# A change to a kernel

A Trainium2 kernel in raw Bass. Each change is traced through the code before it is run; then its result is given, and at the end why.

## The inputs

From the reference program:

~~~python
D_MODEL = 1024
BATCH = 1
SEQ = 512
DEPTH = 4
DEC_BATCH = 1
DEC_SEQ = 32
PAST_LEN = 256
CHUNK = 64
EPS = 1e-6
NEG_INF = -1e30
MIXER_PATTERN = ('gla', 'band_attn', 'rglru')
GLA_HEADS = 4
GLA_DK = D_MODEL // 2 // GLA_HEADS
GLA_DV = D_MODEL // GLA_HEADS
GLA_GATE_RANK = 16
GLA_GATE_TAU = 16.0
GLA_IN = 2 * GLA_HEADS * GLA_DK + 2 * GLA_HEADS * GLA_DV
ATT_HEADS = 16
ATT_DH = D_MODEL // ATT_HEADS
ATT_PREV_CHUNKS = 8
ATT_BAND = ATT_PREV_CHUNKS * CHUNK
ATT_MAX_REL = 128
LRU_WIDTH = ((4 * D_MODEL // 3 + 255) // 256) * 256
LRU_BLOCKS = 16
LRU_BLOCK = LRU_WIDTH // LRU_BLOCKS
CONV_WIDTH = 4
LRU_C = 8.0
D_FF = ((8 * D_MODEL // 3 + 255) // 256) * 256
kernel_name = 'hybrid_streaming_encoder_step'
~~~

The reference program's inputs, by name, type and shape:

~~~text
x_prompt: float32 [1, 512, 1024]
x_sample: float32 [1, 32, 1024]
state_l0_gla: float32 [1, 4, 128, 256]
cache_l1_k: float32 [1, 256, 16, 64]
cache_l1_v: float32 [1, 256, 16, 64]
state_l2_h: float32 [1, 1536]
state_l2_conv: float32 [1, 3, 1536]
state_l3_gla: float32 [1, 4, 128, 256]
l0_norm_mix: float32 [1024]
l0_gla_w_in: float32 [1024, 3072]
l0_gla_w_gate_a: float32 [1024, 16]
l0_gla_w_gate_b: float32 [16, 512]
l0_gla_b_gate: float32 [512]
l0_gla_head_norm: float32 [256]
l0_gla_w_out: float32 [1024, 1024]
l0_norm_ffn: float32 [1024]
l0_ffn_w_in: float32 [1024, 5632]
l0_ffn_w_out: float32 [2816, 1024]
l1_norm_mix: float32 [1024]
l1_att_w_qkv: float32 [1024, 3072]
l1_att_rel_bias: float32 [16, 257]
l1_att_w_out: float32 [1024, 1024]
l1_norm_ffn: float32 [1024]
l1_ffn_w_in: float32 [1024, 5632]
l1_ffn_w_out: float32 [2816, 1024]
l2_norm_mix: float32 [1024]
l2_lru_w_in: float32 [1024, 3072]
l2_lru_conv_w: float32 [4, 1536]
l2_lru_conv_b: float32 [1536]
l2_lru_w_rgate: float32 [16, 96, 96]
l2_lru_b_rgate: float32 [1536]
l2_lru_w_igate: float32 [16, 96, 96]
l2_lru_b_igate: float32 [1536]
l2_lru_lambda: float32 [1536]
l2_lru_w_out: float32 [1536, 1024]
l2_norm_ffn: float32 [1024]
l2_ffn_w_in: float32 [1024, 5632]
l2_ffn_w_out: float32 [2816, 1024]
l3_norm_mix: float32 [1024]
l3_gla_w_in: float32 [1024, 3072]
l3_gla_w_gate_a: float32 [1024, 16]
l3_gla_w_gate_b: float32 [16, 512]
l3_gla_b_gate: float32 [512]
l3_gla_head_norm: float32 [256]
l3_gla_w_out: float32 [1024, 1024]
l3_norm_ffn: float32 [1024]
l3_ffn_w_in: float32 [1024, 5632]
l3_ffn_w_out: float32 [2816, 1024]
final_norm: float32 [1024]
~~~

## The kernel

This version passes the check below. Parts that the changes do not touch are left out, as marked.

~~~python
from contextlib import ExitStack
import concourse.bass as bass
from concourse import mybir
F32 = mybir.dt.float32
F32R = mybir.dt.float32r
U32 = mybir.dt.uint32
ALU = mybir.AluOpType
ACT = mybir.ActivationFunctionType
AX = mybir.AxisListType
ds = bass.ds
P = 128
D_MODEL, SEQ, DEC_SEQ, PAST = 1024, 512, 32, 256
TOK = SEQ + DEC_SEQ
HALF = TOK // 2
XT = D_MODEL // P
# ... lines 16 to 37 left out
LRU_W, LRU_BLK, CONV_W, LRU_C = 1536, 96, 4, 8.0
# ... lines 39 to 69 left out
FT = D_FF // P
FH = FT // 2
KMAX = 12
KQ = XT // 2
UP_PAIRS = ("CCSSSSSSSSS", "SSSSSSSSSSS")
# ... lines 75 to 80 stand in the diff
         ("l0_gla_head_norm", VT), ("l3_gla_head_norm", VT)]
VEC_B = [("l2_lru_conv_b", LT), ("l2_lru_b_rgate", LT), ("l2_lru_b_igate", LT), ("l2_lru_lambda", LT),
# ... lines 83 to 85 left out
    at, out = 0, {}
# ... lines 87 to 97 left out
    at, base = 0, {}
# ... lines 99 to 106 left out
def up_plan(layers):
    number, buffer, h_count, n = {}, {}, {}, 0
    for i in range(layers):
        for hf in range(2):
            run = 0
            for u, kind in enumerate(up_kinds(i, hf, layers)):
                h_count[i, hf, u] = max(h_count.values(), default=0) + (kind == "S")
                run = run + 1 if kind == "S" else 0
# ... lines 115 to 120 stand in the diff
    s_no, s_buf, h_no = up_plan(layers)
    b_no = {at: n for n, at in enumerate(at for at in s_no if s_buf[at] == "B")}
# ... lines 123 to 130 left out
    last = layers - 1
    ctx = ExitStack()
    with ctx:
        def sb(name, shape, dt=F32, c=ctx):
            return c.enter_context(nc.sbuf_tensor(name, shape, dt))
# ... lines 136 to 142 stand in the diff
        w_his, w_los = sb("w_hi", [P, 2 * KMAX + KQ, P], F32R), sb("w_lo", [P, 2 * KMAX + KQ, P], F32R)
        w_hi, w_lo = ([t[:, s * (KMAX + KQ):s * (KMAX + KQ) + KMAX, :] for s in range(2)] for t in (w_his, w_los))
        ident = sb("ident", [P, P])
# ... lines 146 to 156 left out
        rstd = sb("rstd", [P, TOK])
# ... lines 158 to 173 left out
        def make_ffn(a):
            with ExitStack() as c:
                sb("ffn_front0", [P, FH - 4, TOK], F32, c)
# ... lines 177 to 185 stand in the diff
        def make_gla(a):
            b = {n: a("gla_" + n, [P, TOK]) for n in
# ... lines 188 to 200 left out
                b["on"] = sb("gla_on", [P, XT, TOK], F32, c)
# ... lines 202 to 230 left out
        ST, FF, GL, AT, LR, EN = (with_region(m) for m in
                                  (make_start, make_ffn, make_gla, make_att, make_lru, make_end))
        slot = [ctx.enter_context(nc.psum_tensor(f"slot{s}", [P, 2, 512], F32)) for s in range(2)]
        aux = [ctx.enter_context(nc.psum_tensor(f"aux{i}", [P, 2, 512], F32)) for i in range(2)]
        A0, A1, A2, A3 = (aux[i // 2][:, i % 2, :] for i in range(4))
        def halves(ap):
            return ap.rearrange("p (a n) -> p a n", a=2)
        def one(t, m, cols=slice(0, TOK), rows=slice(0, P)):
            return t[rows, ds(m, 1), cols].rearrange("p a n -> p (a n)")
# ... lines 240 to 246 left out
        s_raw = [sem(f"raw_in{s}") for s in range(2)]
        s_mid, s_bm = sem("gla_mid"), sem("gla_b_from_mid")
        s_hi, s_lo, s_mm, s_free = sem("w_hi"), sem("w_lo"), sem("block_done"), sem("block_read")
        s_xt, s_x0, s_xhi, s_xlo = sem("x_turned"), sem("x_start"), sem("xg_hi"), sem("xg_lo")
        s_xsq, s_xad, s_sq = sem("x_square"), sem("square_added"), sem("squares_summed")
        s_st1, s_rms, s_inv, s_st2, s_rstd = (sem(n) for n in ("mean_mm", "rms", "inv_rms", "inv_spread", "inv_ready"))
# ... lines 253 to 260 stand in the diff
        s_asm = sem("gla_sample_scores")
        s_gbh, s_gbl = (sem("gla_" + n) for n in ("gate_b_then_low_hi", "gate_b_then_low_lo"))
        s_at0, s_sin, s_sout, s_hst, s_hrt, s_hn, s_on, s_yv, s_yhi, s_ylo = (sem("gla_" + n) for n in (
# ... lines 264 to 275 left out
        s_lyv, s_lyhi, s_lylo, s_tlm, s_tlr, s_tlo, s_le, s_l = (sem("lru_" + n) for n in (
            "y", "y_hi", "y_lo", "tail_turned", "tail_rows", "tail_out", "lam_exp", "lam"))
        s_xf, s_ym, s_ye, s_yd, s_ya, s_yo = (sem(n) for n in (
# ... lines 279 to 285 stand in the diff
        END_BANKS = ((A3, A2), (A0, A1))
        END_PARTS = ((slice(2 * P, TOK), (2, 3, QT)), (slice(0, 2 * P), (0, 1)))
# ... lines 288 to 318 left out
        def norm_after(i, what):
            if what == "mix_out":
                return f"l{i}_norm_ffn"
            return f"l{i + 1}_norm_mix" if i < last else "final_norm"
        def norm_no(i, name):
            if name == "mix_out":
                return stat_of[i, "ffn"]
            return stat_of[i + 1, "mix"] if i < last else stat_of["final"]
        def next_k(i, name):
            if name == "down0" and up_kinds(i, 1, layers)[0] == "S":
                return "seven"
            n = ORDER.index(name) + 1
            if n < len(ORDER):
                return {"mix_out": MIX_OUT_K[MIXERS[i]], "up0": XT, "down0": FH, "up1": XT, "down1": FH}[ORDER[n]]
            if i == last:
                return None
            return "low" if MIXERS[i + 1] == "gla" else XT
        def split_tiles(i, name):
# ... lines 337 to 346 stand in the diff
            return t[:, at:at + KQ, :].rearrange("p k n -> p (k n)")
        def tiles8(t, at):
            return t[:, at:at + 2 * KQ, :].rearrange("p (a k) n -> p a (k n)", k=KQ)
        def tiles_apart(t, at):
            return t[:, at:at + 3 * KQ, :].rearrange("p (a k) n -> p a (k n)", k=KQ)[:, 0:3:2, :]
        def one4(t, q):
            return t[:, :, ds(q, 1), :].rearrange("p a k n -> p a (k n)")
        def w_raw(at):
            if s_buf[at] == "B":
                return FF["raw_b"], 0, KQ
            return (raws, 0, KMAX) if pair_at(*at) % 2 == 0 else (raws, KMAX, 0)
# ... lines 358 to 360 left out
        def raw_apart(at):
            r, _, rest = w_raw(at)
            return tiles_apart(r, rest)
# ... lines 364 to 372 left out
        def low_part(par, n, tiles=None):
# ... lines 374 to 380 left out
        def _(sp):
# ... lines 382 to 409 left out
            def load(b, par, src, kt, free=None):
                if not (isinstance(b, int) and b < 2):
                    sp.wait_ge(*(free or (s_lo, b - 1)))
                sp.dma_start(raw[par][:, 0:kt, :], src).then_inc(s_raw[par], 16)
# ... lines 414 to 428 left out
            for i in range(layers):
# ... lines 430 to 532 left out
                for hf in range(2):
# ... lines 534 to 549 left out
                    def down_load(m2, free=None):
                        for j in range(2):
                            load(b0 + m2 * 2 + j, (b0 + j) % 2,
# ... lines 553 to 560 stand in the diff
            sp.wait_ge(s_ya, 1)
            sp.dma_start(y_rows[:, 3:4, :], EN["rows"][:, 3:4, :]).then_inc(s_yo, 16)
# ... lines 563 to 568 left out
        def _(act):
# ... lines 570 to 582 left out
            def xg_split(m, norm):
                act.activation(one(xg_hi, m), one(x, m), ACT.Copy, scale=gain(norm, m)).then_inc(s_xhi, 1)
# ... lines 585 to 647 left out
            def decay_abs():
# ... lines 649 to 652 left out
                act.activation(lam_t[0][:, :], lam_t[0][:, :], ACT.Exp, scale=-1.0).then_inc(s_le, 1)
            def gla(i, b0):
                gl = gla_no[i]
                def gate(h):
# ... lines 657 to 666 stand in the diff
                    act.wait_ge(s_bm, q + 1)
                    act.wait_ge(s_qe, q)
# ... lines 669 to 980 left out
            def project_out(i, name, b0, kt):
# ... lines 982 to 1005 left out
                else:
                    with act.Fori(1, XT // 2 - 1) as m2:
                        two(m2, kt)
                two(XT // 2 - 1, next_k(i, name))
            def raw_used(at, b):
                if s_buf[at] == "B":
                    for par in range(2):
                        raw_off[par] -= 16
                else:
                    raw_off[1 - b % 2] += 16
            def raw_landed(at, b):
                if s_buf[at] == "B":
                    act.wait_ge(s_rawb, 48 * (b_no[at] + 1))
# ... lines 1019 to 1021 left out
            def hi_sums(at, b, prev):
                act.wait_ge(s_ws, 3 * s_no[at] + 1)
                act.wait_ge(s_mm, b - 1)
                act.activation(tiles8(w_his, w_slots(b % 2)[0]), tiles8(FF["s"], 0), ACT.Copy).then_inc(s_wh, 1)
            def hi_a11(at, b, prev):
                raw_landed(at, b)
                if prev == "S":
                    act.wait_ge(s_pr, 4 * s_no[at] - 2)
                else:
                    act.wait_ge(s_mm, b)
                act.activation(tiles4(w_his, w_slots(b % 2)[4]), raw4(at, 1), ACT.Copy).then_inc(s_wh, 1)
            def hi_more_sums(at, b, prev):
                act.wait_ge(s_ws, 3 * s_no[at] + 3)
                if prev == "S":
                    act.wait_ge(s_pr, 4 * s_no[at] - 1)
                else:
                    act.wait_ge(s_mm, b - 1)
# ... lines 1039 to 1056 stand in the diff
                else:
                    act.wait_ge(s_free, pair_at(i, hf, u) + 1)
                act.activation(FF["g"], FF["g"], ACT.Silu).then_inc(s_sg, 1)
            def h_high(i, hf, u, kinds):
                if kinds[u] == "S":
                    act.wait_ge(s_h, h_no[i, hf, u])
                else:
                    act.wait_ge(s_free, pair_at(i, hf, u) + 2)
                act.activation(one(FF["h_hi"], u), FF["u"], ACT.Copy).then_inc(s_hhi, 1)
# ... lines 1066 to 1079 stand in the diff
                    silu(i, hf, u, kinds)
                h_high(i, hf, u, kinds)
# ... lines 1082 to 1120 left out
            for i in range(layers):
# ... lines 1122 to 1124 left out
                for hf in range(2):
                    b0, q0, kinds = base[i, f"up{hf}"], (2 * i + hf) * FH, up_kinds(i, hf, layers)
                    for u in range(FH):
                        up_window(i, hf, u, kinds)
# ... lines 1129 to 1136 stand in the diff
                act.wait_ge(s_ea, c + 1)
                act.wait_ge(s_xad, XT - 3 + (XT - 2) * n)
                act.activation(sq_x[1][:, cols], one(x, XT - 1, cols), ACT.Square).then_inc(s_esq, 1)
                act.wait_ge(s_ym, XT - 2)
                act.activation(EN["xf"][1][:, cols], one(x, XT - 1, cols), ACT.Copy,
                               scale=gain("final_norm", XT - 1)).then_inc(s_exf, 1)
# ... lines 1143 to 1153 left out
        def _(dve):
# ... lines 1155 to 1172 left out
            def last_square(k):
                dve.wait_ge(s_xsq, XT * k)
                dve.wait_ge(s_xad, (XT - 2) * k)
                dve.tensor_tensor(sq_sum[:, :], sq_sum[:, :], sq_x[(XT - 1) % 2][:, :], ALU.add).then_inc(s_sq, 1)
            def xg_split(m, norm, u):
                dve.wait_ge(s_xhi, u + 1)
                dve.scalar_tensor_tensor(one(xg_lo, m), one(x, m), gain(norm, m), one(xg_hi, m).bitcast(F32),
                                         ALU.mult, ALU.subtract).then_inc(s_xlo, 1)
# ... lines 1181 to 1363 left out
                    dve.scalar_tensor_tensor(GL["on"][:, 2 * h + j, :], GL["o"][:, j, :], vec_a[:, hn + j:hn + j + 1],
                                             GL["inv"][:, :], ALU.mult, ALU.mult).then_inc(s_on, 1)
# ... lines 1366 to 1419 left out
                dve.tensor_tensor(GL["low"][mid, :], GL["low_in"][mid, :], GL["low"][mid, :].bitcast(F32),
                                  ALU.subtract).then_inc(s_gbl, 1)
# ... lines 1422 to 1644 left out
                def add(n):
                    m = LRU_OUT[n][0]
                    dve.wait_ge(s_mm, out + n + 1)
                    dve.tensor_tensor(halves(one(x, m)), slot[(out + n) % 2][:, :, 0:HALF], halves(one(x, m)),
                                      ALU.add).then_inc(s_free, 1)
# ... lines 1650 to 1696 left out
            def project_out(i, name, b0, kt):
# ... lines 1698 to 1726 left out
                two(XT // 2 - 1, next_k(i, name))
            raw_off = [0, 0]
            def raw_used(at, b):
                if s_buf[at] == "B":
                    for par in range(2):
                        raw_off[par] -= 16
                else:
                    raw_off[1 - b % 2] += 16
            def raw_landed(at, b):
                if s_buf[at] == "B":
                    dve.wait_ge(s_rawb, 48 * (b_no[at] + 1))
# ... lines 1738 to 1740 left out
            def w_sums(at, b):
                (r, first, rest), s, n, to = w_raw(at), FF["s"], 3 * s_no[at], sum_at(b % 2)
                raw_landed(at, b)
                dve.tensor_tensor(tiles8(s, to[0]), tiles8(r, rest), tiles4(r, first).unsqueeze(1).broadcast_to([P, 2, KQ * P]),
                                  ALU.add).then_inc(s_ws, 1)
                dve.wait_ge(s_ws, n + 1)
                dve.tensor_tensor(tiles4(s, to[2]), tiles4(s, to[0]), raw4(at, 1), ALU.add).then_inc(s_ws, 1)
                dve.wait_ge(s_ws, n + 2)
                dve.tensor_tensor(tiles4(s, to[3]), tiles4(s, to[2]), raw4(at, 2), ALU.add).then_inc(s_ws, 1)
            def lo_sums(at, b):
                to = w_slots(b % 2)[0]
                dve.wait_ge(s_wh, 3 * s_no[at] + 1)
                dve.tensor_tensor(tiles8(w_los, to), tiles8(FF["s"], 0), tiles8(w_his, to).bitcast(F32),
                                  ALU.subtract).then_inc(s_wl, 1)
            def lo_a11(at, b, n):
                to = w_slots(b % 2)[4]
                dve.wait_ge(s_wh, 3 * s_no[at] + n)
                dve.tensor_tensor(tiles4(w_los, to), raw4(at, 1), tiles4(w_his, to).bitcast(F32),
                                  ALU.subtract).then_inc(s_wl, 1)
            def lo_more_sums(at, b, n):
                to = min(w_slots(b % 2)[2:4])
                dve.wait_ge(s_wh, 3 * s_no[at] + n)
# ... lines 1763 to 1780 stand in the diff
                dve.wait_ge(s_hlo, (2 * at[0] + at[1]) * FH + at[2])
                if at[2] == 0:
                    dve.wait_ge(s_xd, XT * (2 * at[0] + 1))
                cd = up_banks(at[1], at[2], p0)[0]
# ... lines 1785 to 1795 left out
            def product(i, hf, u, kinds):
# ... lines 1797 to 1801 left out
                else:
                    dve.wait_ge(s_mm, b + 2)
                    dve.tensor_tensor(FF["y"][:, 2:4, :], up_banks(hf, u, p0)[1][:, :, 0:HALF], FF["y"][:, 0:2, :],
                                      ALU.mult).then_inc(s_free, 1)
            def h_low(i, hf, u):
# ... lines 1807 to 1818 stand in the diff
                dve.scalar_tensor_tensor(tq[:, 2, :], xq[:, 3, :], -1.0, tq[:, 0, :], ALU.mult, ALU.subtract).then_inc(s_tdve, 1)
# ... lines 1820 to 1826 stand in the diff
                at, b, p0 = (i, hf, u), pair_at(i, hf, u), pair_at(i, hf, u) % 2
                if kinds[u] == "S":
# ... lines 1829 to 1893 left out
            for i in range(layers):
# ... lines 1895 to 1897 left out
                for hf in range(2):
                    b0, q0, kinds = base[i, f"up{hf}"], (2 * i + hf) * FH, up_kinds(i, hf, layers)
                    for u in range(FH):
                        up_window(i, hf, u, kinds)
# ... lines 1902 to 1909 stand in the diff
                rows = slice(at, at + in_.shape[0])
# ... lines 1911 to 2372 left out
            def seven_products(i, hf, u, b):
# ... lines 2374 to 2376 left out
                def times(to, w_at, hi, lo, start, stop, low_ready):
# ... lines 2378 to 2382 left out
                    for k in range(KQ):
                        ins = pe.matmul(to, w_los[:, w_at + k, :], hi(k), start=False, stop=(stop and k == KQ - 1),
                                        skip_group_check=True)
# ... lines 2386 to 2388 left out
                def from_x(k0, half):
                    cols = slice(half * HALF, (half + 1) * HALF)
# ... lines 2391 to 2397 stand in the diff
                times(d_, at[1], *from_t(1), True, True, (s_wl, 3 * n + 1)).then_inc(s_pr, 1)
                pe.wait_ge(s_wh, third)
                times(b_, at[2], *from_t(2), True, True, (s_wl, third)).then_inc(s_mm, 1)
                pe.wait_ge(s_wh, 3 * n + 3)
                times(a, at[4], *from_x(0, 0), True, True, (s_wl, 3 * n + 3)).then_inc(s_pr, 1)
                pe.wait_ge(s_out7, 5 * n + 1)
                times(c, at[3], *from_x(KQ, 1), False, True, (s_wl, 3 * n + 3)).then_inc(s_pr, 1)
                pe.wait_ge(s_hi, b + 2)
# ... lines 2406 to 2411 stand in the diff
                    mm_block(b0, p0, kt, hi, lo, ready=ready, free=free)
                    whole_block(b0 + 1, 1 - p0, kt, hi, lo, free=free)
                with pe.Fori(1, XT // 2) as m2:
                    whole_block(b0 + m2 * 2, p0, kt, hi, lo)
                    whole_block(b0 + m2 * 2 + 1, 1 - p0, kt, hi, lo)
            for i in range(layers):
# ... lines 2418 to 2422 left out
                for hf in range(2):
                    b0 = base[i, f"up{hf}"]
                    kinds = up_kinds(i, hf, layers)
                    for u, kind in enumerate(kinds):
# ... lines 2427 to 2433 left out
                        else:
                            for j, bank in enumerate(up_banks(hf, u, b0 % 2)):
                                whole_block(b + j, (b0 + j) % 2, XT, xg_hi, xg_lo, bank=bank,
                                            free=b + j - 1 if hf == 0 and u == 1 else b - 2)
# ... lines 2438 to 2443 stand in the diff
        def _(pool):
# ... lines 2445 to 2464 left out
                def add(m, par):
                    pool.wait_ge(s_xsq, m + (XT * (k - 1) + 1))
                    if m > 1:
                        pool.wait_ge(s_xad, m + ((XT - 2) * (k - 1) - 1))
                    pool.tensor_tensor(sq_sum[:, :], sq_sum[:, :], sq_x[par][:, :], ALU.add).then_inc(s_xad, 1)
# ... lines 2470 to 2511 left out
            def lru(i, b0):
# ... lines 2513 to 2545 left out
                for n in range(XT * LRU_BLOCKS + LRU_PERIOD):
# ... lines 2547 to 2555 stand in the diff
         (1, LRU_W), (1, CPAD, LRU_W), (1, LRU_W), (1, CPAD, LRU_W), (1, 4, 128, 256), (1, 4, 128, 256)]
# ... lines 2557 to 2574 left out
~~~

## The check

Each version is built for the chip and then run in the instruction-level simulator with its race detector on. The run must end, and the outputs must be finite and agree with the reference within bounds. A version can fail by a data race, a semaphore race, a deadlock, NaN or inf, wrong values, a read of memory that it has not written, or a refusal by the build. The simulator fills memory that was never written with NaN and refuses most reads of bytes that still belong to an earlier tile.

## Change 1, to the kernel above

~~~diff
--- before.py
+++ after.py
@@ -75,6 +75,9 @@
 LAST_PAIRS = "SSSSSSSSSSS"
 T_X_AT, T_HI_AT = (1, 2, 5, 6), (3, 4, 7, 8)
 T_SUM_AT, T_LO_AT = (0, 3, 8, 11), (7, 8, 15, 16)
+H_SUM_AT, T_DVE, T_ACT = (0, 3, 7, 11), 32, 12
+DOWN_PAIRS = (3, 5)
+KX = FH - XT
 VEC_A = [("l0_norm_mix", XT), ("l0_norm_ffn", XT), ("l1_norm_mix", XT), ("l1_norm_ffn", XT),
          ("l2_norm_mix", XT), ("l2_norm_ffn", XT), ("l3_norm_mix", XT), ("l3_norm_ffn", XT),
          ("final_norm", XT), ("l0_gla_b_gate", 4), ("l3_gla_b_gate", 4),
@@ -115,6 +118,9 @@
                 if run:
                     number[i, hf, u], buffer[i, hf, u] = n, "BA"[(run - 1) % 2]
                     n += 1
+        for j in range(len(DOWN_PAIRS) if i < layers - 1 else 0):
+            number[i, "down", j], buffer[i, "down", j] = n, "BA"[j % 2]
+            n += 1
     return number, buffer, h_count
 def encoder_step(nc, d, o, layers=4):
     base, total_blocks = schedule(layers)
@@ -136,7 +142,13 @@
         def sem(name):
             return ctx.enter_context(nc.semaphore(name))
         x = sb("x", [P, XT, TOK])
+        with ExitStack() as front:
+            sb("xg_hi_front", [P, (XT - 2) * TOK + 2 * KX * P], F32, front)
+            down_v = sb("down_v", [P, HALF], F32, front)
         xg_hi = sb("xg_hi", [P, XT, TOK], F32R)
+        with ExitStack() as front:
+            sb("xg_lo_front", [P, (XT - 2) * TOK + 2 * KX * P], F32, front)
+            down_u2 = sb("down_u2", [P, HALF], F32, front)
         xg_lo = sb("xg_lo", [P, XT, TOK], F32R)
         raws = sb("raw", [P, 2 * KMAX, P])
         raw = [raws[:, s * KMAX:(s + 1) * KMAX, :] for s in range(2)]
@@ -177,9 +189,11 @@
                 xq = [sb(f"ffn_xq{n}", [P, 4, HALF], F32, c) for n in range(2)]
                 sb("ffn_front1", [P, FH - 4, TOK], F32, c)
                 tq = [sb(f"ffn_tq{n}", [P, 4, HALF], F32, c) for n in range(2)]
+                sb("ffn_front2", [P, 4 * HALF], F32, c)
+                hq, hs = (sb(n, [P, 4, KQ, HALF], F32, c) for n in ("ffn_h_whole", "ffn_h_sums"))
             b = dict(h_hi=a("h_hi", [P, FH, TOK], F32R), h_lo=a("h_lo", [P, FH, TOK], F32R), y=a("ffn_y", [P, 4, HALF]),
                      t_hi=a("ffn_t_hi", [P, 4, KQ, HALF], F32R), t_lo=a("ffn_t_lo", [P, 4, KQ, HALF], F32R),
-                     raw_b=a("ffn_raw_b", [P, 2 * XT, P]), s=a("ffn_w_sums", [P, 4 * KQ, P]), xq=xq, tq=tq)
+                     raw_b=a("ffn_raw_b", [P, 2 * XT, P]), s=a("ffn_w_sums", [P, 4 * KQ, P]), xq=xq, tq=tq, hq=hq, hs=hs)
             b["g"] = b["y"][:, 0:2, :].rearrange("p a n -> p (a n)")
             b["u"] = b["y"][:, 2:4, :].rearrange("p a n -> p (a n)")
             return b
@@ -253,8 +267,8 @@
         s_sg, s_h, s_hhi, s_hlo = sem("ffn_silu"), sem("ffn_h"), sem("h_hi"), sem("h_lo")
         s_rawb, s_ws, s_wh, s_wl, s_pr = (sem("seven_" + n) for n in ("raw_b_in", "w_sums", "w_hi", "w_lo", "product"))
         s_out7, s_dcp, s_tact, s_tdve, s_xd = sem("seven_summed"), sem("seven_d_b_copied"), sem("t_act"), sem("t_dve"), sem("x_from_scaled")
-        s_wb, s_gm, s_z, s_abs, s_exp, s_ln, s_mn, s_g, s_b, s_e, s_df, s_ekd = (sem("gla_" + n) for n in (
-            "gate_b_in", "gate_mm", "z", "abs", "exp", "ln", "min", "g", "cumsum", "exps", "diff", "exp_kd"))
+        s_wb, s_gm, s_z, s_ez, s_ln, s_mn, s_g, s_b, s_e, s_df, s_ekd = (sem("gla_" + n) for n in (
+            "gate_b_in", "gate_mm", "z", "abs_then_exp", "ln", "min", "g", "cumsum", "exps", "diff", "exp_kd"))
         s_qe, s_ke, s_kd, s_vtm, s_vte, s_kdm, s_kde, s_atm, s_ate, s_um, s_s, s_om, s_oe, s_sil = (sem("gla_" + n) for n in (
             "qe", "ke", "kd", "v_turned", "v_rows", "kd_turned", "kd_rows", "scores", "masked", "outer", "state",
             "o_mm", "o_read", "silu"))
@@ -279,7 +293,7 @@
             "end_x_gain", "end_turned", "end_rows", "end_scaled_dve", "end_scaled_act", "y_out"))
         s_eh, s_ea, s_esq, s_exf, s_esum, s_est, s_erms, s_einv, s_etn = (sem("end_part_" + n) for n in (
             "mm", "x", "square", "x_gain", "squares_summed", "mean_mm", "rms", "inv_rms", "turned"))
-        s_hp = sem("head_square")
+        s_hp, s_hx = sem("head_square"), sem("down_h_whole")
         def one3(t, n, a, b, parts=slice(0, P)):
             return t[parts, ds(n, 1), a:b].rearrange("p a n -> p (a n)")
         ORDER = ["mix_in", "mix_out", "up0", "down0", "up1", "down1"]
@@ -337,10 +351,16 @@
             return XT * (1 + 2 * i + (name == "down1"))
         v_sum, u2_sum = sq_x[0][:, 0:HALF], sq_x[1][:, 0:HALF]
         def up_banks(hf, u, p0):
-            pair = aux if u % 2 == 0 and (hf or u) else slot
+            pair = aux if hf != "down" and u % 2 == 0 and (hf or u) else slot
             return pair[p0], pair[1 - p0]
         def pair_at(i, hf, u):
+            if hf == "down":
+                return base[i, "down1"] + DOWN_PAIRS[u]
             return base[i, f"up{hf}"] + 2 * u
+        def extra_raw(p0):
+            return raw[p0][:, KQ:KQ + 2 * KX, :].rearrange("p (k a) n -> p k a n", a=2)
+        def extra(t):
+            return t[:, XT - 2:XT, :].rearrange("p a n -> p (a n)")[:, 0:2 * KX * P].rearrange("p (a k n) -> p a k n", a=2, k=KX)
         def w_slots(p0):
             return ((0, 4, 8, 12, 20, 16, 24), (20, 24, 16, 12, 4, 0, 8))[p0]
         def tiles4(t, at):
@@ -553,8 +573,33 @@
                                  wo[:, hf * FH:(hf + 1) * FH, ds(m2 * (2 * P) + j * P, P)], FH, free=None if j else free)
                     after = after_seven(i, hf, FH)
                     down_load(0, after and after[0])
-                    with sp.Fori(1, XT // 2) as m2:
-                        down_load(m2)
+                    if hf == 0 or i == last:
+                        with sp.Fori(1, XT // 2) as m2:
+                            down_load(m2)
+                        continue
+                    def wo_tiles(k0, k1, m, n=1):
+                        return wo[:, FH + k0:FH + k1, m * P:(m + n) * P]
+                    def pair_load(j):
+                        at = (i, "down", j)
+                        b, p1, m = pair_at(*at), pair_at(*at) % 2, DOWN_PAIRS[j]
+                        (into, first, rest) = w_raw(at)
+                        here, there = (s_rawb, s_rawb) if s_buf[at] == "B" else (s_raw[p1], s_raw[1 - p1])
+                        sp.dma_start(into[:, first:first + KQ, :], wo_tiles(0, KQ, m + 1)).then_inc(here, 16)
+                        sp.dma_start(into[:, rest:rest + KQ, :], wo_tiles(KQ, XT, m + 1)).then_inc(there, 16)
+                        sp.dma_start(into[:, rest + KQ:rest + 3 * KQ, :], wo_tiles(0, XT, m)).then_inc(there, 16)
+                    def extra_load(j):
+                        p1, m = pair_at(i, "down", j) % 2, DOWN_PAIRS[j]
+                        sp.dma_start(extra_raw(p1).rearrange("p k a n -> p k (a n)"), wo_tiles(XT, FH, m, 2)).then_inc(s_raw[p1], 16)
+                    sp.wait_ge(s_lo, b0)
+                    pair_load(0)
+                    load(b0 + 2, b0 % 2, wo_tiles(0, FH, 2), FH)
+                    sp.wait_ge(s_lo, b0 + 2)
+                    extra_load(0)
+                    sp.wait_ge(s_lo, b0 + 4)
+                    pair_load(1)
+                    sp.wait_ge(s_ws, 3 * s_no[i, "down", 1] + 1)
+                    extra_load(1)
+                    load(b0 + 7, (b0 + 7) % 2, wo_tiles(0, FH, XT - 1), FH, free=(s_lo, b0 + 7))
             y_rows = o[0].rearrange("a (t p) n -> (a p) t n", p=P)
             sp.wait_ge(s_yd, 1)
             sp.dma_start(y_rows[:, 2:3, :], EN["rows"][:, 2:3, :]).then_inc(s_yo, 16)
@@ -657,10 +702,10 @@
                     q = h + 4 * gl
                     act.wait_ge(s_z, q + 1)
                     act.wait_ge(s_g, q)
-                    act.activation(GL["ez"][:, :], GL["z"][:, :], ACT.Abs).then_inc(s_abs, 1)
-                    act.wait_ge(s_abs, q + 1)
-                    act.activation(GL["ez"][:, :], GL["ez"][:, :], ACT.Exp, scale=-1.0).then_inc(s_exp, 1)
-                    act.wait_ge(s_exp, q + 1)
+                    act.activation(GL["ez"][:, :], GL["z"][:, :], ACT.Abs).then_inc(s_ez, 1)
+                    act.wait_ge(s_ez, 2 * q + 1)
+                    act.activation(GL["ez"][:, :], GL["ez"][:, :], ACT.Exp, scale=-1.0).then_inc(s_ez, 1)
+                    act.wait_ge(s_ez, 2 * q + 2)
                     act.activation(GL["ez"][:, :], GL["ez"][:, :], ACT.Ln, bias=1.0).then_inc(s_ln, 1)
                 def decays(h):
                     q, dec = h + 4 * gl, GL["dec"][h % 2]
@@ -1039,18 +1084,69 @@
                 act.activation(tiles8(w_his, min(w_slots(b % 2)[2:4])), tiles8(FF["s"], 2 * KQ), ACT.Copy).then_inc(s_wh, 1)
             def hi_rest(at, b):
                 act.wait_ge(s_mm, b)
-                act.activation(tiles_apart(w_his, w_slots(b % 2)[5]), raw_apart(at), ACT.Copy).then_inc(s_hi, 2)
+                act.activation(tiles_apart(w_his, w_slots(b % 2)[5]), raw_apart(at), ACT.Copy).then_inc(s_hi, 1 if at[1] == "down" else 2)
                 raw_used(at, b)
+            def hi_extra(at, b):
+                p1, second = b % 2, at[2] > 0
+                if second:
+                    raw_off[p1] += 16
+                act.wait_ge(s_raw[p1], (b - p1) * 8 + (16 + raw_off[p1]))
+                if second:
+                    act.wait_ge(s_mm, b)
+                act.activation(extra(xg_hi)[:, 0, :, :], extra_raw(p1)[:, :, 0, :], ACT.Copy)
+                act.activation(extra(xg_hi)[:, 1, :, :], extra_raw(p1)[:, :, 1, :], ACT.Copy, scale=-1.0).then_inc(s_hi, 1)
+            def t_half(i, q):
+                act.wait_ge(s_tdve, T_DVE * i + 16 + H_SUM_AT[q] + 3)
+                act.activation(one4(FF["t_hi"], q), one4(FF["hs"], q), ACT.Copy).then_inc(s_tact, 1)
+            def project_seven(i, b0):
+                p0 = b0 % 2
+                b3 = b0 + DOWN_PAIRS[0]
+                one_at, two_at = (i, "down", 0), (i, "down", 1)
+                def x_ready(m):
+                    act.wait_ge(s_xd, XT * (2 * i + 1) + m + 1)
+                    x_square(norm_no(i, "down1"), m, m % 2, first=(m == 0))
+                    xg_split(m, norm_after(i, "down1"))
+                split(b0 + 1, 1 - p0, FH)
+                t_half(i, 0)
+                t_half(i, 1)
+                split(b0 + 2, p0, FH)
+                x_ready(0)
+                t_half(i, 2)
+                t_half(i, 3)
+                hi_sums(one_at, b3, None)
+                hi_more_sums(one_at, b3, None)
+                hi_extra(one_at, b3)
+                x_ready(1)
+                hi_a11(one_at, b3, None)
+                hi_rest(one_at, b3)
+                x_ready(2)
+                copy_product(one_at, b3 % 2, "d")
+                copy_product(one_at, b3 % 2, "b")
+                hi_sums(two_at, b3 + 2, "S")
+                hi_a11(two_at, b3 + 2, "S")
+                hi_more_sums(two_at, b3 + 2, "S")
+                hi_rest(two_at, b3 + 2)
+                hi_extra(two_at, b3 + 2)
+                copy_product(two_at, b3 % 2, "d")
+                copy_product(two_at, b3 % 2, "b")
+                x_ready(3)
+                x_ready(4)
+                split(b0 + 7, 1 - p0, FH)
+                split(b0 + 8, p0, next_k(i, "down1"))
+                x_ready(5)
+                x_ready(6)
+                x_ready(7)
             def copy_product(at, p0, which):
                 n = s_no[at]
+                v_to, u2_to = (down_v[:, :], down_u2[:, :]) if at[1] == "down" else (v_sum, u2_sum)
                 if which == "d":
                     act.wait_ge(s_pr, 4 * n + 1)
                     if n:
                         act.wait_ge(s_out7, 5 * n)
-                    act.activation(v_sum, up_banks(at[1], at[2], p0)[0][:, 1, 0:HALF], ACT.Copy).then_inc(s_dcp, 1)
+                    act.activation(v_to, up_banks(at[1], at[2], p0)[0][:, 1, 0:HALF], ACT.Copy).then_inc(s_dcp, 1)
                 else:
                     act.wait_ge(s_mm, pair_at(*at) + 1)
-                    act.activation(u2_sum, up_banks(at[1], at[2], p0)[1][:, 1, 0:HALF], ACT.Copy).then_inc(s_dcp, 1)
+                    act.activation(u2_to, up_banks(at[1], at[2], p0)[1][:, 1, 0:HALF], ACT.Copy).then_inc(s_dcp, 1)
             def silu(i, hf, u, kinds):
                 if kinds[u] == "S":
                     act.wait_ge(s_out7, 5 * s_no[i, hf, u] + 4)
@@ -1066,14 +1162,14 @@
             def t_x(i, q):
                 norm, xq = f"l{i}_norm_ffn", FF["xq"][q % 2]
                 if q >= 2:
-                    act.wait_ge(s_tdve, 16 * i + T_SUM_AT[q - 2] + 3)
+                    act.wait_ge(s_tdve, T_DVE * i + T_SUM_AT[q - 2] + 3)
                 elif i:
-                    act.wait_ge(s_tdve, 16 * i)
+                    act.wait_ge(s_tdve, T_DVE * i)
                 act.activation(xq[:, 0:2, :].rearrange("p a n -> p (a n)"), one(x, q), ACT.Copy, scale=gain(norm, q))
                 act.activation(xq[:, 2:4, :].rearrange("p a n -> p (a n)"), one(x, q + KQ), ACT.Copy,
                                scale=gain(norm, q + KQ)).then_inc(s_tact, 1)
             def t_high(i, q):
-                act.wait_ge(s_tdve, 16 * i + T_SUM_AT[q] + 3)
+                act.wait_ge(s_tdve, T_DVE * i + T_SUM_AT[q] + 3)
                 act.activation(one4(FF["t_hi"], q), FF["tq"][q % 2][:, :, :], ACT.Copy).then_inc(s_tact, 1)
             def finish(i, hf, u, kinds):
                 if kinds[u] == "S":
@@ -1129,8 +1225,10 @@
                     finish(i, hf, FH - 1, kinds)
                     if i == last and hf == 1:
                         last_project(i, base[i, "down1"], FH)
+                    elif hf:
+                        project_seven(i, base[i, "down1"])
                     else:
-                        project_out(i, f"down{hf}", base[i, f"down{hf}"], FH)
+                        project_out(i, "down0", base[i, "down0"], FH)
             n, y_rows = stat_of["final"] - 1, o[0].rearrange("a (t p) n -> (a p) t n", p=P)
             for c, (cols, tiles) in enumerate(END_PARTS):
                 t = tiles[1]
@@ -1763,18 +1861,126 @@
                 dve.tensor_tensor(tiles8(w_los, to), tiles8(FF["s"], 2 * KQ), tiles8(w_his, to).bitcast(F32),
                                   ALU.subtract).then_inc(s_wl, 1)
             def lo_rest(at, b):
-                to = w_slots(b % 2)[5]
-                dve.wait_ge(s_hi, b + 2)
+                to, inc = w_slots(b % 2)[5], 1 if at[1] == "down" else 2
+                dve.wait_ge(s_hi, b + 1 if at[1:] == ("down", 1) else b + 2)
                 dve.tensor_tensor(tiles_apart(w_los, to), raw_apart(at), tiles_apart(w_his, to).bitcast(F32),
-                                  ALU.subtract).then_inc(s_lo, 2)
+                                  ALU.subtract).then_inc(s_lo, inc)
                 raw_used(at, b)
+            def lo_extra(at, b):
+                p1 = b % 2
+                if at[2]:
+                    raw_off[p1] += 16
+                dve.wait_ge(s_hi, b + 2 if at[2] else b + 1)
+                dve.tensor_tensor(extra(xg_lo)[:, 0, :, :], extra_raw(p1)[:, :, 0, :], extra(xg_hi)[:, 0, :, :].bitcast(F32),
+                                  ALU.subtract)
+                dve.scalar_tensor_tensor(extra(xg_lo)[:, 1, :, :], extra_raw(p1)[:, :, 1, :], -1.0,
+                                         extra(xg_hi)[:, 1, :, :].bitcast(F32), ALU.mult, ALU.subtract).then_inc(s_lo, 1)
             def c_plus_d(at, p0):
                 dve.wait_ge(s_dcp, 2 * s_no[at] + 1)
-                dve.tensor_tensor(v_sum, up_banks(at[1], at[2], p0)[0][:, 0, 0:HALF], v_sum, ALU.add).then_inc(s_out7, 1)
+                v = down_v[:, :] if at[1] == "down" else v_sum
+                dve.tensor_tensor(v, up_banks(at[1], at[2], p0)[0][:, 0, 0:HALF], v, ALU.add).then_inc(s_out7, 1)
             def a_plus_b(at, p0):
                 dve.wait_ge(s_pr, 4 * s_no[at] + 2)
                 dve.wait_ge(s_dcp, 2 * s_no[at] + 2)
-                dve.tensor_tensor(u2_sum, up_banks(at[1], at[2], p0)[1][:, 0, 0:HALF], u2_sum, ALU.add).then_inc(s_out7, 1)
+                u2 = down_u2[:, :] if at[1] == "down" else u2_sum
+                dve.tensor_tensor(u2, up_banks(at[1], at[2], p0)[1][:, 0, 0:HALF], u2, ALU.add).then_inc(s_out7, 1)
+            def down_middle(at, b):
+                n, cd = s_no[at], up_banks(at[1], at[2], b % 2)[0]
+                dve.wait_ge(s_pr, 4 * n + 4)
+                dve.wait_ge(s_out7, 5 * n + 2)
+                dve.wait_ge(s_xd, XT * (2 * at[0] + 1) + DOWN_PAIRS[at[2]])
+                dve.tensor_tensor(FF["y"][:, 1:3, :], cd[:, :, 0:HALF], down_u2[:, :].unsqueeze(1).broadcast_to([P, 2, HALF]),
+                                  ALU.add).then_inc(s_free, 1)
+                dve.tensor_tensor(down_v[:, :], down_v[:, :], down_u2[:, :], ALU.add).then_inc(s_out7, 1)
+                dve.wait_ge(s_free, b + 1)
+                dve.tensor_tensor(FF["y"][:, 1, :], FF["y"][:, 1, :], rstd[:, HALF:TOK], ALU.mult)
+            def down_ends(at, b):
+                n, ab = s_no[at], up_banks(at[1], at[2], b % 2)[1]
+                dve.wait_ge(s_mm, b + 2)
+                dve.wait_ge(s_out7, 5 * n + 3)
+                dve.tensor_tensor(FF["y"][:, 3, :], ab[:, 1, 0:HALF], down_v[:, :], ALU.add).then_inc(s_out7, 1)
+                dve.tensor_tensor(FF["y"][:, 0, :], ab[:, 0, 0:HALF], rstd[:, 0:HALF], ALU.mult).then_inc(s_free, 1)
+                dve.wait_ge(s_out7, 5 * n + 4)
+                dve.tensor_tensor(FF["y"][:, 2:4, :], FF["y"][:, 2:4, :], halves(rstd[:, :]), ALU.mult).then_inc(s_out7, 1)
+            def down_adds(at, b):
+                m = DOWN_PAIRS[at[2]]
+                dve.wait_ge(s_free, b + 2)
+                dve.tensor_tensor(one(x, m), FF["g"], one(x, m), ALU.add).then_inc(s_xd, 1)
+                dve.wait_ge(s_out7, 5 * s_no[at] + 5)
+                dve.tensor_tensor(one(x, m + 1), one(x, m + 1), FF["u"], ALU.subtract).then_inc(s_xd, 1)
+            def h_sum(i, q):
+                at, hq, tq = T_DVE * i + 16 + H_SUM_AT[q], FF["hq"][:, :, q, :], FF["hs"][:, :, q, :]
+                dve.wait_ge(s_hx, XT * i + 2 * q + 2)
+                dve.tensor_tensor(tq[:, 0:2, :], hq[:, 0:4:3, :], hq[:, 1:2, :].broadcast_to([P, 2, HALF]),
+                                  ALU.subtract).then_inc(s_tdve, 1)
+                dve.wait_ge(s_tdve, at + 1)
+                dve.scalar_tensor_tensor(tq[:, 2, :], hq[:, 3, :], -1.0, tq[:, 0, :], ALU.mult, ALU.subtract).then_inc(s_tdve, 1)
+                dve.wait_ge(s_tdve, at + 2)
+                dve.scalar_tensor_tensor(tq[:, 3, :], tq[:, 2, :], -1.0, hq[:, 2, :], ALU.mult, ALU.subtract).then_inc(s_tdve, 1)
+            def h_sum_low(i, q):
+                dve.wait_ge(s_tact, T_ACT * i + 8 + q + 1)
+                dve.tensor_tensor(one4(FF["t_lo"], q), one4(FF["hs"], q), one4(FF["t_hi"], q).bitcast(F32),
+                                  ALU.subtract).then_inc(s_tdve, 1)
+            def project_seven(i, b0):
+                p0, norm = b0 % 2, norm_after(i, "down1")
+                b3 = b0 + DOWN_PAIRS[0]
+                one_at, two_at = (i, "down", 0), (i, "down", 1)
+                def add(m, b):
+                    dve.wait_ge(s_mm, b + 1)
+                    if m:
+                        dve.wait_ge(s_xd, XT * (2 * i + 1) + m)
+                    dve.tensor_tensor(FF["y"][:, 0:2, :], slot[b % 2][:, :, 0:HALF], halves(rstd[:, :]), ALU.mult).then_inc(s_free, 1)
+                    dve.wait_ge(s_free, b + 1)
+                    dve.tensor_tensor(one(x, m), FF["g"], one(x, m), ALU.add).then_inc(s_xd, 1)
+                def low(m):
+                    xg_split(m, norm, m + split_tiles(i, "down1"))
+                split(b0 + 1, 1 - p0, FH)
+                h_sum(i, 0)
+                h_sum(i, 1)
+                h_sum_low(i, 0)
+                add(0, b0)
+                split(b0 + 2, p0, FH)
+                h_sum(i, 2)
+                low(0)
+                h_sum_low(i, 1)
+                h_sum(i, 3)
+                h_sum_low(i, 2)
+                w_sums(one_at, b3)
+                h_sum_low(i, 3)
+                add(1, b0 + 1)
+                lo_sums(one_at, b3)
+                lo_more_sums(one_at, b3, 2)
+                lo_extra(one_at, b3)
+                low(1)
+                add(2, b0 + 2)
+                lo_a11(one_at, b3, 3)
+                lo_rest(one_at, b3)
+                low(2)
+                c_plus_d(one_at, b3 % 2)
+                a_plus_b(one_at, b3 % 2)
+                w_sums(two_at, b3 + 2)
+                lo_sums(two_at, b3 + 2)
+                lo_a11(two_at, b3 + 2, 2)
+                lo_more_sums(two_at, b3 + 2, 3)
+                down_middle(one_at, b3)
+                down_ends(one_at, b3)
+                lo_rest(two_at, b3 + 2)
+                lo_extra(two_at, b3 + 2)
+                down_adds(one_at, b3)
+                c_plus_d(two_at, b3 % 2)
+                low(3)
+                low(4)
+                a_plus_b(two_at, b3 % 2)
+                split(b0 + 7, 1 - p0, FH)
+                down_middle(two_at, b3 + 2)
+                down_ends(two_at, b3 + 2)
+                down_adds(two_at, b3 + 2)
+                split(b0 + 8, p0, next_k(i, "down1"))
+                low(5)
+                low(6)
+                add(7, b0 + 7)
+                last_square(norm_no(i, "down1"))
+                low(7)
             def c_d_added(at, p0):
                 dve.wait_ge(s_pr, 4 * s_no[at] + 4)
                 dve.wait_ge(s_out7, 5 * s_no[at] + 2)
@@ -1807,12 +2013,12 @@
                 dve.wait_ge(s_hhi, (2 * i + hf) * FH + u + 1)
                 dve.tensor_tensor(one(FF["h_lo"], u), FF["u"], one(FF["h_hi"], u).bitcast(F32), ALU.subtract).then_inc(s_hlo, 1)
             def t_sum(i, q):
-                at, xq, tq = 16 * i + T_SUM_AT[q], FF["xq"][q % 2], FF["tq"][q % 2]
-                dve.wait_ge(s_tact, 8 * i + T_X_AT[q])
+                at, xq, tq = T_DVE * i + T_SUM_AT[q], FF["xq"][q % 2], FF["tq"][q % 2]
+                dve.wait_ge(s_tact, T_ACT * i + T_X_AT[q])
                 if q >= 2:
-                    dve.wait_ge(s_tdve, 16 * i + T_LO_AT[q - 2])
+                    dve.wait_ge(s_tdve, T_DVE * i + T_LO_AT[q - 2])
                 elif i:
-                    dve.wait_ge(s_tdve, 16 * i)
+                    dve.wait_ge(s_tdve, T_DVE * i)
                 dve.tensor_tensor(tq[:, 0:2, :], xq[:, 0:4:3, :], xq[:, 1:2, :].broadcast_to([P, 2, HALF]),
                                   ALU.subtract).then_inc(s_tdve, 1)
                 dve.wait_ge(s_tdve, at + 1)
@@ -1820,7 +2026,7 @@
                 dve.wait_ge(s_tdve, at + 2)
                 dve.scalar_tensor_tensor(tq[:, 3, :], tq[:, 2, :], -1.0, xq[:, 2, :], ALU.mult, ALU.subtract).then_inc(s_tdve, 1)
             def t_low(i, q):
-                dve.wait_ge(s_tact, 8 * i + T_HI_AT[q])
+                dve.wait_ge(s_tact, T_ACT * i + T_HI_AT[q])
                 dve.tensor_tensor(one4(FF["t_lo"], q), FF["tq"][q % 2][:, :, :], one4(FF["t_hi"], q).bitcast(F32),
                                   ALU.subtract).then_inc(s_tdve, 1)
             def finish(i, hf, u, kinds):
@@ -1902,8 +2108,10 @@
                     finish(i, hf, FH - 1, kinds)
                     if i == last and hf == 1:
                         last_project(i, base[i, "down1"], FH)
+                    elif hf:
+                        project_seven(i, base[i, "down1"])
                     else:
-                        project_out(i, f"down{hf}", base[i, f"down{hf}"], FH)
+                        project_out(i, "down0", base[i, "down0"], FH)
         @block.tensor
         def _(pe):
             def turn(out, in_, at=0):
@@ -2391,7 +2599,7 @@
                     return (lambda k: xg_hi[:, k0 + k, cols]), (lambda k: xg_lo[:, k0 + k, cols])
                 a11_second = u > 0 and up_kinds(i, hf, layers)[u - 1] == "S"
                 pe.wait_ge(s_free, b - 2)
-                pe.wait_ge(s_tdve, 16 * (i + 1))
+                pe.wait_ge(s_tdve, T_DVE * i + 16)
                 third = 3 * n + (3 if a11_second else 2)
                 pe.wait_ge(s_wh, 3 * n + 1)
                 times(c, at[0], *from_t(0), True, True, (s_wl, 3 * n + 1))
@@ -2406,6 +2614,63 @@
                 times(d_, at[5], *from_t(3), False, True, (s_lo, b + 2)).then_inc(s_pr, 1)
                 pe.wait_ge(s_out7, 5 * n + 2)
                 times(a, at[6], *from_x(KQ, 0), False, True, (s_lo, b + 2)).then_inc(s_mm, 1)
+            def seven_of_down(i, j):
+                at, h_hi, h_lo = (i, "down", j), FF["h_hi"], FF["h_lo"]
+                n, b = s_no[at], pair_at(*at)
+                (cd, ab), slots = up_banks("down", j, b % 2), w_slots(b % 2)
+                c, d_, a, b_ = cd[:, 0, 0:HALF], cd[:, 1, 0:HALF], ab[:, 0, 0:HALF], ab[:, 1, 0:HALF]
+                def times(to, w_at, hi, lo, start, low_ready):
+                    for k in range(KQ):
+                        pe.matmul(to, w_his[:, w_at + k, :], hi(k), start=(start and k == 0), stop=False, skip_group_check=True)
+                    for k in range(KQ):
+                        pe.matmul(to, w_his[:, w_at + k, :], lo(k), start=False, stop=False, skip_group_check=True)
+                    pe.wait_ge(*low_ready)
+                    for k in range(KQ):
+                        ins = pe.matmul(to, w_los[:, w_at + k, :], hi(k), start=False, stop=(start and k == KQ - 1),
+                                        skip_group_check=True)
+                    return ins
+                def of_t(s):
+                    return (lambda k: FF["t_hi"][:, s, k, :]), (lambda k: FF["t_lo"][:, s, k, :])
+                def of_h(k0, half):
+                    cols = slice(half * HALF, (half + 1) * HALF)
+                    return (lambda k: h_hi[:, k0 + k, cols]), (lambda k: h_lo[:, k0 + k, cols])
+                def rest_of(to, which, half, start):
+                    hi, lo = of_h(XT, half)
+                    for t, of, first in ((xg_hi, hi, True), (xg_hi, lo, False), (xg_lo, hi, False)):
+                        for k in range(KX):
+                            ins = pe.matmul(to, extra(t)[:, which, k, :], of(k), start=(start and first and k == 0),
+                                            stop=(t is xg_lo and k == KX - 1), skip_group_check=True)
+                    return ins
+                third = 3 * n + (3 if j else 2)
+                pe.wait_ge(s_free, b - 1)
+                pe.wait_ge(s_tdve, T_DVE * i + 32)
+                pe.wait_ge(s_wh, 3 * n + 1)
+                times(c, slots[0], *of_t(0), True, (s_wl, 3 * n + 1))
+                times(d_, slots[1], *of_t(1), True, (s_wl, 3 * n + 1)).then_inc(s_pr, 1)
+                pe.wait_ge(s_wh, third)
+                pe.wait_ge(s_free, b)
+                times(b_, slots[2], *of_t(2), True, (s_wl, third)).then_inc(s_mm, 1)
+                pe.wait_ge(s_wh, 3 * n + 3)
+                times(a, slots[4], *of_h(0, 0), True, (s_wl, 3 * n + 3)).then_inc(s_pr, 1)
+                pe.wait_ge(s_out7, 5 * n + 1)
+                times(c, slots[3], *of_h(KQ, 1), False, (s_wl, 3 * n + 3)).then_inc(s_pr, 1)
+                pe.wait_ge(s_hi, b + 2)
+                pe.wait_ge(s_lo, b + 2)
+                rest_of(c, 0, 1, False)
+                times(d_, slots[5], *of_t(3), False, (s_lo, b + 2))
+                rest_of(d_, 1, 0, False).then_inc(s_pr, 1)
+                pe.wait_ge(s_out7, 5 * n + 2)
+                times(a, slots[6], *of_h(KQ, 0), False, (s_lo, b + 2))
+                rest_of(a, 0, 0, False)
+                rest_of(b_, 1, 1, True).then_inc(s_mm, 1)
+            def project_seven(i, b0, ready):
+                p0, hi, lo = b0 % 2, FF["h_hi"], FF["h_lo"]
+                mm_block(b0, p0, FH, hi, lo, ready=ready, free=b0 - 2)
+                whole_block(b0 + 1, 1 - p0, FH, hi, lo, free=b0 - 2)
+                whole_block(b0 + 2, p0, FH, hi, lo)
+                seven_of_down(i, 0)
+                seven_of_down(i, 1)
+                whole_block(b0 + 7, 1 - p0, FH, hi, lo)
             def project_out(b0, kt, hi, lo, ready, free=None):
                 p0 = b0 % 2
                 if ready:
@@ -2438,6 +2703,8 @@
                     q0 = (2 * i + hf) * FH
                     if i == last and hf == 1:
                         last_project(base[i, "down1"], q0)
+                    elif hf:
+                        project_seven(i, base[i, "down1"], (s_hlo, lambda n: q0 + n + 1))
                     else:
                         project_out(base[i, f"down{hf}"], FH, FF["h_hi"], FF["h_lo"], (s_hlo, lambda n: q0 + n + 1), base[i, f"down{hf}"] - 2)
         @block.gpsimd
@@ -2547,9 +2814,18 @@
                     for g, m in groups_at(n):
                         group_step(g, m)
                 return ((s_tlo, 64),)
+            def whole_h(i):
+                pool.wait_ge(s_pr, 4 * s_no[i, 1, FH - 1] + 4)
+                for q in range(KQ):
+                    for half, k in ((0, q), (2, q + KQ)):
+                        pool.wait_ge(s_hlo, (2 * i + 1) * FH + k + 1)
+                        pool.tensor_tensor(FF["hq"][:, half:half + 2, q, :], halves(one(FF["h_hi"], k)).bitcast(F32),
+                                           halves(one(FF["h_lo"], k)).bitcast(F32), ALU.add).then_inc(s_hx, 1)
             for i in range(layers):
                 stored = {"gla": gla, "att": attention, "lru": lru}[MIXERS[i]](i, base[i, "mix_in"])
                 x_norm_sum(norm_no(i, "mix_out"), stored)
+                if i < last:
+                    whole_h(i)
                 x_norm_sum(norm_no(i, "down1"))
 _OUTS = [(1, SEQ, D_MODEL), (1, DEC_SEQ, D_MODEL), (1, 4, 128, 256), (1, 4, 128, 256),
          (1, SEQ, ATT_HEADS, ATT_DH), (1, SEQ, ATT_HEADS, ATT_DH), (1, DEC_SEQ, ATT_HEADS, ATT_DH), (1, DEC_SEQ, ATT_HEADS, ATT_DH),
~~~

### Trace

1. The diff, hunk by hunk.
- Constants `H_SUM_AT`, `T_DVE`, `T_ACT`, `DOWN_PAIRS = (3, 5)`, `KX`.
- `up_plan`: two "down" entries per layer but the last, buffers "B" then "A".
- `down_v`/`down_u2` placed over the tails of xg_hi/xg_lo; `hq`, `hs` placed in the FFN region.
- `s_ez` merges two GLA semaphores; `s_hx` is new.
- `up_banks`, `pair_at`, `extra_raw`, `extra`.
- SP: `pair_load`, `extra_load` on s_rawb and s_raw.
- ACT: `hi_extra`, `t_half`, `project_seven`, other copy targets.
- DVE: `lo_extra`, `down_middle`, `down_ends`, `down_adds`, `h_sum`, `project_seven`.
- PE: `seven_of_down`. Pool: `whole_h`. Tick multiples become T_DVE and T_ACT.

2. Sizes. D_FF = 2816, so FT = 22, FH = 11, KX = 3. `extra` takes 768 of the 1088 floats in tiles 6 and 7; the scratch starts right after it and needs 272 of the remaining 320. It fits. Does a later gain copy overwrite `extra` too soon? `x_ready(6)` waits for `s_xd` 8(2i+1)+7, raised by the last `down_adds`, which follows `s_mm, b + 2` of the second pair. Closed.

3. `hq`, `hs`. Offsets in bytes: front0 15232, xq to 23936, front1 to 39168, tq to 47872, front2 to 52224. In the dict order h_hi and h_lo are 23936 each and y is 4352, so `hq` begins at 52224, exactly on t_hi, and `hs` on t_lo. Pool fills hq after `s_pr` 4n+4 of the last up pair, the last product using t. `t_half` writes t_hi[q] after the third increment of `h_sum(q)`, which has read hq[q]; `h_sum_low` turns hs[q] into t_lo[q] in place, element for element. Closed.

4. Ticks. The DVE order is sum0 (0–2), sum1 (3–5), low0 (6), sum2 (7–9), low1 (10), sum3 (11–13), low2 (14), low3 (15). This matches `(0, 3, 7, 11)` and 32 per layer. ACT makes 8 + 4 = 12. GLA `s_ez` is 2 per gate: waits 2q+1 and 2q+2. Closed.

5. PSUM. With b = b0+3, the cd slot was last block b0+1: `s_free, b - 1` = b0+2 covers it. The ab slot was b0+2: `s_free, b` = b0+3 covers it. For the second pair, `down_middle` raises b0+4 and `down_ends` b0+5, matching again. Rewriting c waits for `s_out7` 5n+1, and d's first half was copied before that; a and b_ wait for 5n+2. Per pair, out7 gets c_plus_d, a_plus_b, middle, ends, ends: five. Closed.

6. The raw counts. Let p0 = b0%2 and p1 = 1-p0; pairs b0+3 and b0+5 both have parity p1, and so does b0+7. Let B be the s_raw[p1] value once block b0+1 has landed, that is (b0+1-p1)*8 + 16 + off, where off is `raw_off[p1]` at that point.

SP's increments on s_raw[p1], in order:
- `extra_load(0)`: B+16.
- `pair_load(1)`, first DMA (`here`): B+32.
- `extra_load(1)`: B+48.
- `load(b0 + 7, ...)`: B+64.

`pair_load(0)` is buffer "B": all three DMAs go to s_rawb, 48, as `raw_landed` expects.

7. Does ACT count the same? `hi_extra(one_at, b3)` waits for (b0+3-p1)*8 + 16 + off = B+16, right for extra 0. Next `hi_rest(one_at, b3)` calls `raw_used`, whose "B" branch does `raw_off[par] -= 16` for both parities. That branch says the pair put nothing on s_raw; yet extra 0 put 16 on p1. `if second: raw_off[p1] += 16` does not run for the first pair, so off is now 16 short on p1.

8. Could the second pair make it up? `raw_used` for "A" adds 16 to `raw_off[1 - b % 2]`, which is p0, for the two `there` DMAs. `hi_extra(two_at, b3 + 2)` then adds 16 to p1, returning it to off, and waits for (b0+5-p1)*8 + 16 + off = B+32. Extra 1 completes only at B+48. The wait is met by extra 0 plus the `here` load, with nothing from `extra_load(1)` required. Its other wait, `s_mm, b`, orders PE's end of pair one, not this DMA. The shortage is real on printed lines.

9. DVE keeps the same accounts: `lo_rest` calls `raw_used`, and `lo_extra` adds only `if at[2]`. Earlier still, `w_sums(two_at, b3 + 2)` calls `raw_landed`. Its "A" branch is left out; if it uses the same form as `hi_extra`, its p1 target is B+16, already reached by extra 0, so this wait by itself does not require the `here` DMA, which writes raw[p1][0:KQ]. The p0 wait counts the other two DMAs; they follow the `here` DMA on the same queue, and the Trainium skill's DMA page says each engine's increment lands only after that engine's earlier writes, so that wait likely covers the `here` DMA too. The finding does not depend on that branch: step 8 suffices.

10. Does the error fade? Assuming the omitted `split` has the same form, block b0+7 has target B+48, met by extra 1, while its own load makes B+64. `raw_off` persists, so later p1 blocks in the next layer stay one load behind. There the load of a block is issued only after its slot's previous split (`s_lo, b - 1`), so a split could read the slot before or while it is refilled.

11. Could the shortage hang instead? Targets are too low, never too high, so no wait starves on it. Could other orderings hide it? SP issues extra 1 after `s_ws` 3n+1, probably well before ACT reads it, so values may be right in time at first; but no semaphore orders the write into raw[p1][4:10] with ACT's read of `extra_raw(p1)`. The access stays unordered on every schedule.

12. Remaining places. s_hi and s_lo rise by 1 in each of extra and rest, b+1 then b+2; `lo_rest` for the second pair waits b+1 because rest comes first there. SP waits `s_lo, b0 + 4` before `pair_load(1)`, after `lo_extra` has consumed extra 0; `s_ws` 3n+1 follows `lo_extra(one)`, so raw[p1][4:10] is free for extra 1. In `down_middle`, the multiply of y[1] carries no semaphore, but `down_adds` waits on a later op of the same FIFO engine, `s_free, b + 2`. These close or are secondary.

13. Weighing. The one certain fault is the missing +16 on raw_off[p1] after the first down pair: ACT and DVE read raw weight tiles under waits that an older load already satisfies, against the DMA write. The first layer's second pair meets it. A data race report is the expected first failure; the alternatives are a semaphore race on s_raw, whose in-flight increments become indistinct, and wrong values from stale tiles.

Verdict before the run: it fails with a data race (chance of passing: 6 in 100).

### Result

The version failed with a data race.

~~~text
RaceCondition: Single-core race (core 0)
READ(raw) without proper synchronization with prior op WRITE(raw) that updates raw_in0 to 720, but this READ only waited on raw_in0 >= 704. The prior op is SDMA packets on HWDGE queue of SP (qSPDynamicHW) engines 0,1,2,3,4,5,6,7,8,9,10,11,12,13,14,15 (#153 on engine 0).
Prior Instruction I-304 :  SP DMACopy wait:S[seven_w_sums]>=64 out=[dt.float32@raw_set+512:[[3072, 128], [256, 3], [1, 256]]] in=[dt.float32@in_l0_ffn_w_out_dram_set+2491008:[[1024, 128], [131072, 3], [1, 256]]] queue=qSPDynamicHW mode=Copy oob_is_err=True cce_op=AluOpType.bypass single_packet=False ant_dge_precooked=True  update:S[raw_in0]+=16
Current Instruction I-2080 : ACT Activation wait:S[block_done]>=90 out=[dt.float32r@xg_hi_set+3264:[[4352, 128], [1, 384]]] in=[dt.float32@raw_set+512:[[3072, 128], [256, 3], [1, 128]], 0, 1, 0] func=ActivationFunctionType.Copy 
~~~

## Trying a fix

Steps 7 and 8 found this: I-304 is `extra_load(1)`, reaching 720 (B+48) on `raw_in0`; I-2080 is the second `hi_extra`, waiting for 704 (B+32). Both engines must count the first extra's 16; ACT after its already correct wait, DVE in `lo_extra`, step 9's twin.

~~~diff
--- before.py
+++ after.py
@@ -1092,4 +1092,6 @@
                     raw_off[p1] += 16
                 act.wait_ge(s_raw[p1], (b - p1) * 8 + (16 + raw_off[p1]))
+                if not second:
+                    raw_off[p1] += 16
                 if second:
                     act.wait_ge(s_mm, b)
@@ -1869,6 +1871,5 @@
             def lo_extra(at, b):
                 p1 = b % 2
-                if at[2]:
-                    raw_off[p1] += 16
+                raw_off[p1] += 16
                 dve.wait_ge(s_hi, b + 2 if at[2] else b + 1)
                 dve.tensor_tensor(extra(xg_lo)[:, 0, :, :], extra_raw(p1)[:, :, 0, :], extra(xg_hi)[:, 0, :, :].bitcast(F32),
~~~

The first extra now cancels the -16 on p1, so the second `hi_extra` waits for B+48, and block b0+7, with the likely form of `split`, for B+64. The `here` tiles should get B+32, which also places `extra_load(1)` after them. No target exceeds what SP supplies before it, so no new deadlock is seen. The main risk is a second fault in the code beyond this read, such as `down_adds` or the next layer, which the first run never reached. Chance of passing: 70 in 100.

The patched version passed the check.

The run confirms that the two corrected counts pass the check, and shows no second fault behind the first; the patched version was not run on a chip. The patch cures the fault: the second `hi_extra` now requires `extra_load(1)` to have landed. It gives up no load, block or overlap beyond the order the data needs. The `lo_extra` hunk was not tested alone, and the targets for block b0+7 and for the `here` tiles rest on guesses at the left-out `split` and at the left-out branch of `raw_landed`.

## Why change 1 failed

The deciding rule comes from the Trainium skill's DMA page: once a DMA's full count has arrived, its data has landed; a wait that earlier loads can fill orders nothing about a later one.

Before the change, a buffer "B" pair put its loads on `s_rawb` and none on `s_raw`, so `raw_off[par] -= 16` for both parities kept every later target exact. With the change, the first extra's 16 on `s_raw[p1]` went uncounted, so on a chip the second `hi_extra` could read old or half-landed weights.

The trace in hindsight. The forecast of a data race was right. Steps 7 and 8 decided it, and they hold: the missing 16 after `hi_rest(one_at, b3)`, then a target of B+32 where extra 1 needs B+48.

Step 9's claim on `w_sums` rested on the left-out "A" branch of `raw_landed`, and step 10's on the left-out `split`. The message reports only the ACT read; the second hunk makes DVE's count agree too. Step 11's timing remark is an estimate; whether values would be wrong was not run.

The patched version keeps the pair offsets, bank waits and tick counts that steps 2 to 5 closed.

To carry over. When a change adds a DMA on a semaphore whose wait targets carry a running correction, list that semaphore's increments in issue order and recompute every later target, including the branch that assumes this kind of block loads nothing on it.
